# A change to a kernel

A Trainium2 kernel in raw Bass. Each change is traced through the code before it is run; then its result is given, and at the end why.

## The inputs

From the reference program:

~~~python
D_MODEL = 2048
BATCH = 1
SEQ = 256
DEPTH = 1
DEC_BATCH = 8
DEC_SEQ = 1
PAST_LEN = 2048
PAGE_SIZE = 128
N_META = 16
N_HEADS = 8
DK = D_MODEL // 16
DV = D_MODEL // N_HEADS
D_CONV = D_MODEL
CONV_W = 3
D_FF = 11 * D_MODEL // 4
CHUNK = 128
EPS = 1e-6
D_IN_PROJ = 4 * D_CONV + 2 * N_HEADS * DK + 3 * N_HEADS * DV + 2 * N_HEADS
kernel_name = 'hybrid_shortconv_mlstm_decoder_step'
_drawn_inputs = setup_inputs
def setup_inputs(seed: int = 0) -> dict:
    key = jax.random.key(seed)
    ks = jax.random.split(key, 20)
    def nrm(k, shape, scale):
        return jax.random.normal(k, shape, jnp.float32) * scale
    return {
        'x_prompt': nrm(ks[0], (BATCH, SEQ, D_MODEL), 1.0),
        'x_sample': nrm(ks[1], (DEC_BATCH, DEC_SEQ, D_MODEL), 1.0),
        'state_mlstm_C': nrm(ks[2], (DEPTH, DEC_BATCH, N_HEADS, DK, DV), DK ** -0.5),
        'state_mlstm_n': nrm(ks[3], (DEPTH, DEC_BATCH, N_HEADS, DK), DK ** -0.5),
        'state_mlstm_m': nrm(ks[4], (DEPTH, DEC_BATCH, N_HEADS), 1.0),
        'state_shortconv': nrm(ks[5], (DEPTH, DEC_BATCH, CONV_W - 1, D_CONV), 0.5),
        'state_ffnconv': nrm(ks[6], (DEPTH, DEC_BATCH, CONV_W - 1, 2 * D_FF), 0.5),
        'meta_tokens': nrm(ks[7], (N_META, D_MODEL), 1.0),
        'norm1_g': 1.0 + nrm(ks[8], (DEPTH, D_MODEL), 0.02),
        'w_in': nrm(ks[9], (DEPTH, D_MODEL, D_IN_PROJ), D_MODEL ** -0.5),
        'b_if': jnp.concatenate([nrm(ks[10], (DEPTH, N_HEADS), 0.1),
                                 3.0 + nrm(ks[11], (DEPTH, N_HEADS), 0.5)], axis=-1),
        'w_shortconv': nrm(ks[12], (DEPTH, CONV_W, D_CONV), CONV_W ** -0.5),
        'w_out': nrm(ks[13], (DEPTH, D_MODEL, D_MODEL), D_MODEL ** -0.5),
        'norm2_g': 1.0 + nrm(ks[14], (DEPTH, D_MODEL), 0.02),
        'w_up': nrm(ks[15], (DEPTH, D_MODEL, 2 * D_FF), D_MODEL ** -0.5),
        'w_ffconv': nrm(ks[16], (DEPTH, CONV_W, 2 * D_FF), CONV_W ** -0.5),
        'w_down': nrm(ks[17], (DEPTH, D_FF, D_MODEL), D_FF ** -0.5),
        'norm_f_g': 1.0 + nrm(ks[18], (D_MODEL,), 0.02),
    }
def setup_inputs(seed=0):
    import zlib
    import numpy as np
    out = dict(_drawn_inputs(seed))
    spreads = {}
    factors = {'norm2_g': 2.904, 'norm_f_g': 2.826}
    for name, (base, spread) in spreads.items():
        noise = np.random.default_rng([zlib.crc32(name.encode()), seed]).standard_normal(out[name].shape)
        drawn = base * np.exp(spread * noise) if base else spread * noise
        out[name] = __import__('jax').numpy.asarray(drawn.astype(out[name].dtype))
    for name, factor in factors.items():
        out[name] = (out[name] * factor).astype(out[name].dtype)
    return out
~~~

## The kernel

This version passes the check below. Parts that the changes do not touch are left out, as marked.

~~~python
import numpy as np
import concourse.bass as bass
from concourse import mybir
from contextlib import ExitStack
def hybrid_decoder_step(nc, ins, outs, scratch_rows, scratch_v, scratch_q):
    f32, f32r = mybir.dt.float32, mybir.dt.float32r
    ALU, ACT = mybir.AluOpType, mybir.ActivationFunctionType
    (x_prompt, x_sample, state_C, state_n, state_m, state_sconv, state_fconv, meta, norm1_g,
     w_in, b_if, w_sconv, w_out, norm2_g, w_up, w_fconv, w_down, norm_f_g) = ins
    (y_prompt, y_sample, p_C, p_n, p_m, p_sconv, p_fconv,
     s_C, s_n, s_m, s_sconv, s_fconv) = outs
    P = 128
    D = w_in.shape[1]
# ... lines 14 to 16 left out
    H = state_C.shape[2]
    DK, DV = state_C.shape[3], state_C.shape[4]
# ... lines 19 to 21 left out
    KT = D // P
    FT = DFF // P
    TP = NMETA + SEQ
    NT = TP + NS
    CW = w_sconv.shape[1]
    C0 = NMETA - 2 * (CW - 1)
    M0 = NMETA - (CW - 1)
    NCU = NT - C0
    NM = NT - M0
    PM = TP - M0
    NF = NT - NMETA
    T2 = TP - 2 * P
    TL = NT - 2 * P
    NLAST = CW - 1 + NS
    OU, OC, OB = 0, D, 2 * D
    OQ = 3 * D
    OK = OQ + H * DK
    OV = OK + H * DK
# ... lines 40 to 43 left out
    GS = P // NS
    JG = DK // GS
    QC = DV + 8
    PB = 6 * KT + CW * 2 * FT + 8
    KU = 8
    RING = 4
# ... lines 50 to 63 left out
    Q1, Q2 = P - M0, 2 * P - M0
    W1 = PM
    W2 = W1 + PM - Q1
    WG = W2 + T2
# ... lines 68 to 73 stand in the diff
            return ctx.enter_context(nc.sbuf_tensor(name, shape, dt))
        def sem(name):
            return ctx.enter_context(nc.semaphore(name))
        xres = sb("xres", [P, KT, NT])
        xh = sb("xh", [P, KT, NT], f32r)
        xl = sb("xl", [P, KT, NT], f32r)
        w_raw = sb("w_raw", [P, RING, KU * P])
        w_hi = sb("w_hi", [P, RING, KU * P], f32r)
        w_lo = sb("w_lo", [P, RING, KU * P], f32r)
        ident = sb("ident", [P, P])
        ones = sb("ones", [P, P])
        vecs = sb("vecs", [P, 6 * KT + CW * 2 * FT])
        rbc = sb("rbc", [P, NT])
# ... lines 87 to 102 left out
        cursor = [0]
        def at(name, shape, dt=f32):
            size = int(np.prod(shape[1:])) * 4
            size = (size + 31) // 32 * 32
            t = nc.alloc_sbuf_tensor_at(name, shape, dt, offset=base + cursor[0])
            cursor[0] += size
            assert cursor[0] <= REGION, (name, cursor[0])
            return t
        mh = at("mh", [P, KT, NM], f32r)
        ml = at("ml", [P, KT, NM], f32r)
        c_st = at("c_st", [P, NS, DV])
        sample_0 = cursor[0]
        vg = at("vg", [P, DV])
        qkd_g = at("qkd_g", [P, 3 * JG])
        sacc = at("sacc", [P, 2, DV])
        qkd24 = at("qkd24", [3 * NS, DK])
        qkd = at("qkd", [P, NS, 3])
        kv = at("kv", [P, 2, DV])
        assert cursor[0] <= sample_0 + NS * DV * 4
# ... lines 122 to 130 stand in the diff
        arg = at("arg", [P, WN])
        wx_0 = cursor[0]
        p_lo = at("p_lo", [P, NM], f32r)
        cursor[0] = wx_0
# ... lines 135 to 141 left out
        pc = at("pc", [P, DV + 1])
        v24 = at("v24", [3 * NS, DV])
# ... lines 144 to 159 left out
        cursor[0] = 0
        x_tok = at("x_tok", [P, 3, D])
        var_rows = at("var_rows", [6 * KT, P])
# ... lines 163 to 170 stand in the diff
        ssq = at("ssq", [P, 3])
        rms = at("rms", [P, 3])
        msq = at("msq", [P, 3])
        rtok = at("rtok", [P, 3])
        assert cursor[0] <= 2 * KT * NM * 4
        cursor[0] = 2 * KT * NM * 4
# ... lines 177 to 179 left out
        gw = at("gw", [P, KT, 2 * H])
        gex = at("gex", [GR, NT])
        assert cursor[0] <= 2 * KT * NM * 4 + 2 * NS * DV * 4
        cursor[0] = 2 * KT * NM * 4 + 2 * NS * DV * 4 + 22 * 1024
        sq_junk = at("sq_junk", [P, D])
        cursor[0] = 2 * KT * NM * 4 + 2 * NS * DV * 4 + 30 * 1024
        diag = at("diag", [P, 3, P])
        gz = at("gz", [GR, NT])
        gabs = at("gabs", [GR, NT])
# ... lines 189 to 199 left out
        cursor[0] = 2 * KT * NM * 4
# ... lines 201 to 218 left out
        cursor[0] = 0
        hl = at("hl", [P, FC, NF], f32r)
        cursor[0] = hh_b
        hh = at("hh", [P, FC, NF], f32r)
        yt = at("yt", [P, 2, D])
        cursor[0] = FC * NF * 4
        ys = at("ys", [NS, D])
        cursor[0] = cursor_co
        uo = at("uo", [2 * FT, NLAST, P])
        bank = [ctx.enter_context(nc.psum_tensor(f"strip{i}", [P, 512], f32)) for i in range(RING)]
        aux = [ctx.enter_context(nc.psum_tensor(f"aux{i}", [P, 512], f32)) for i in range(4)]
        unit_landed = [sem(f"unit_landed{i}") for i in range(RING)]
        hi_done = sem("hi_done")
        lo_done = sem("lo_done")
        unit_used = sem("unit_used")
        evacuated = sem("evacuated")
        norm_in, params_in, states_in, gates_in = sem("norm_in"), sem("params_in"), sem("states_in"), sem("gates_in")
        x_in = [sem(f"x_in{q}") for q in range(4)]
        ends_in = sem("ends_in")
        first_lo, mp_done, bias_done = sem("first_lo"), sem("mp_done"), sem("bias_done")
# ... lines 239 to 241 left out
        x_turned, x_copied, x_kept, xh_done, xl_done = (
            sem("x_turned"), sem("x_copied"), sem("x_kept"), sem("xh_done"), sem("xl_done"))
        gw_split, gz_done, scale_done, msq_clear, bias_in = (
            sem("gw_split"), sem("gz_done"), sem("scale_done"), sem("msq_clear"), sem("bias_in"))
        ssq_done, ms_done, rms_done, rtok_done, diag_done = (
            sem("ssq_done"), sem("ms_done"), sem("rms_done"), sem("rtok_done"), sem("diag_done"))
        r_spread, r_done = sem("r_spread"), sem("r_done")
        f_turned, g_step, g_act = sem("f_turned"), sem("g_step"), sem("g_act")
# ... lines 250 to 252 left out
        c_first_in = sem("c_first_in")
        c_in, c_stored, vs_stored, vb_in, pc_stored = (
            sem("c_in"), sem("c_stored"), sem("vs_stored"), sem("vb_in"), sem("pc_stored"))
# ... lines 256 to 265 left out
        dec_done, kv_ready, c_updated, sacc_step = sem("dec_done"), sem("kv_ready"), sem("c_updated"), sem("sacc_step")
# ... lines 267 to 275 left out
            sem("fconv_step"), sem("sig_f"), sem("gg_done"), sem("hid_done"), sem("hid_split"))
        x3_step, y_turned, y_copied, ssqf_done, rf_step, rf_root, y_done, y1_done = (
            sem("x3_step"), sem("y_turned"), sem("y_copied"), sem("ssqf_done"), sem("rf_step"),
# ... lines 279 to 285 stand in the diff
        def out_of(s):
            return s + 1 + RING
        def col(c, j):
            return vecs[:, bass.ds(c * KT + j, 1)]
        @block.sync
        def _(sp):
# ... lines 292 to 294 left out
            sp.sem_inc(lo_done, RING)
            def load_x(q):
                for j, a, b, src in x_t:
                    c = slice(q * D // 4, (q + 1) * D // 4)
                    sp.dma_start(x_tok[a:b, j, c], src[:, c]).then_inc(x_in[q], 16)
            def load(u, slot, src, kk):
                sp.wait_ge(lo_done, u + 1)
                sp.dma_start(w_raw[:, slot, 0:kk * P].rearrange("p (k n) -> p k n", k=kk),
                             src).then_inc(unit_landed[slot], 16)
            w_in_v = w_in[0].rearrange("(k p) n -> p k n", p=P)
# ... lines 305 to 307 left out
            def load_strip(u, i, view, c):
                for h in range(2):
                    load(u + h, (i + h) % RING, view[:, h * KU:(h + 1) * KU, bass.ds(c, P)], KU)
            def front(n):
                for s, c in enumerate((OQ + n * DK, OK + n * DK, OV + n * DV, OV + n * DV + P)):
                    load_strip(n * HEAD_U + 2 * s, 2 * s, w_in_v, c)
# ... lines 314 to 329 stand in the diff
                sp.dma_start(var_rows[3 * KT:6 * KT, :], w_sconv[0].rearrange("c (j p) -> (c j) p", p=P))\
                 .then_inc(params_in, 16)
                sp.dma_start(wf_rows[:, :, :], w_fconv[0].rearrange("c (f p) -> f c p", p=P)).then_inc(params_in, 16)
                sp.wait_ge(const_done, 6)
                sp.dma_start(sc_rows[:, :, :], state_sconv[0].rearrange("b t (j p) -> (b t j) p", p=P)
                            .rearrange("(h r) p -> r h p", h=2)).then_inc(states_in, 16)
                sp.dma_start(n_rows[:, :], state_n[0].rearrange("b h k -> (b h) k")).then_inc(states_in, 16)
# ... lines 337 to 344 stand in the diff
                        load_strip(n * HEAD_U + 8 + 12 * jj + 2 * s, 2 * s, w_in_v, n * DV + o + jj * P)
            first_front()
            with sp.Fori(0, H - 1) as n:
# ... lines 348 to 350 left out
            with sp.Fori(0, KT // 4) as i:
                for q in range(4):
                    load_strip(i * 8 + (U_B + 2 * q), 2 * q, w_out_v, i * (4 * P) + q * P)
            for c in range(CH):
                u0 = U_C + c * U_CH
                with sp.Fori(1, FC // 2 + 1) as i:
# ... lines 357 to 366 left out
            for i, (t, h) in enumerate(((0, 0), (0, 1), (0, 2), (1, 2), (0, 3))):
                c = slice(h * D // 4, (h + 1) * D // 4)
                sp.wait_ge(y_done, i + 1)
                sp.dma_start(y_prompt[0, t * P:(t + 1) * P, c], yt[:, t, c]).then_inc(stored, 16)
            sp.wait_ge(y_done, 6)
            sp.dma_start(y_sample[:, 0, :], ys[:, :]).then_inc(stored, 16)
        @block.gpsimd
        def _(g):
            g.memset(ident[:, :], 0.0).then_inc(const_done, 1)
            g.memset(ones[:, :], 1.0).then_inc(const_done, 1)
            g.wait_ge(const_done, 2)
            g.affine_select(out=ident[:, :], in_=ident[:, :], compare_op=ALU.not_equal, fill=1.0,
                            base=0, pattern=[[-1, P]], channel_multiplier=1).then_inc(const_done, 1)
            g.memset(acc[:, :], 0.0).then_inc(const_done, 1)
            g.memset(msq[:, :], 1.0).then_inc(msq_clear, 1)
# ... lines 382 to 409 stand in the diff
            g.memset(arg[:, :], 0.0).then_inc(const_done, 1)
            g.memset(pt[:, :], 0.0).then_inc(const_done, 1)
            g.memset(v_tok[:, 0:2, :], 1.0).then_inc(const_done, 1)
# ... lines 413 to 415 left out
            g.memset(v_tok[0:T2, 2, DV:DV + 1], 1.0).then_inc(const_done, 1)
            for c0, q0, s0, nr, nq in ((0, M0, 0, P, PM), (W1, P, P, P, PM - Q1), (W2, 2 * P, 2 * P, T2, T2)):
                g.affine_select(out=mask[0:nr, c0:c0 + nq], in_=mask[0:nr, c0:c0 + nq], compare_op=ALU.is_ge,
# ... lines 419 to 422 left out
            def spread(lo, n):
# ... lines 424 to 428 left out
            g.tensor_tensor(pre_s[:, :, :], pre_s[:, :, :], ts, ALU.add).then_inc(pre_step, 1)
            def conv_state():
# ... lines 431 to 437 left out
                g.tensor_tensor(pre_f[:, :, :], pre_f[:, :, :], tmp_f[:, :, :], ALU.add).then_inc(pre_step, 1)
            dec = rb[:, R_DEC:R_DEC + NS]
            def back(n, first=False):
# ... lines 441 to 453 left out
                g.tensor_tensor(qkd[:, :, 1], k_t[:, TP:NT], wsc[:, :], ALU.mult).then_inc(qkd_done, 1)
# ... lines 455 to 458 left out
                g.tensor_tensor(sn[:, :], sn[:, :], qkd[:, :, 1], ALU.add).then_inc(sn_done, 1)
# ... lines 460 to 465 left out
                for jj in range(2):
# ... lines 467 to 470 left out
                    if jj == 0:
                        ps = n * PST
                        g.wait_ge(p_done, n + 1)
                        g.tensor_tensor(wx[:, Q1:PM], pt[:, Q1:PM], pt[:, W1:W2], ALU.add).then_inc(psum_step, 1)
# ... lines 475 to 477 left out
                        g.tensor_tensor(wx[:, Q2:PM], wx[:, Q2:PM], pt[:, W2:WG], ALU.add).then_inc(psum_step, 1)
                        g.wait_ge(psum_step, ps + 4)
                        g.tensor_tensor(p_hi[:, :], wx[:, 0:NM], ones[:, 0:1].broadcast_to([P, NM]), ALU.mult).then_inc(psum_step, 1)
# ... lines 481 to 501 stand in the diff
                    g.tensor_tensor(a_gated[:, :], bs[:, :], cv[:, :], ALU.mult).then_inc(a_done, 1)
                    g.wait_ge(a_done, j + 1)
                    g.wait_ge(sig_a, j + 1)
# ... lines 505 to 509 left out
                    g.wait_ge(h_step, n * HST + HST)
                    g.wait_ge(hs_step, n + 1)
                    g.tensor_tensor(so[:, :], so[:, :], h_t[:, jj, :], ALU.mult).then_inc(b_done, 1)
                    g.wait_ge(ag_done, j + 1)
# ... lines 514 to 519 stand in the diff
            with g.Fori(0, KT) as m:
                g.wait_ge(sq_done, m + 2)
                g.wait_ge(acc_done, m + 1)
                g.tensor_tensor(acc[:, :], acc[:, :], sqs[:, :], ALU.add).then_inc(acc_done, 1)
# ... lines 524 to 533 left out
            with g.Fori(KT, 2 * KT - 1) as m:
                g.wait_ge(sq_done, m + 2)
                g.wait_ge(acc_done, m + 1)
                g.tensor_tensor(acc[:, 0:NF], acc[:, 0:NF], sqs[:, 0:NF], ALU.add).then_inc(acc_done, 1)
        @block.scalar
        def _(act):
            def split_hi(u, slot, n16):
                act.wait_ge(unit_landed[slot], n16)
                act.wait_ge(unit_used, u + 1)
                act.activation(w_hi[:, slot, :], w_raw[:, slot, :], ACT.Copy).then_inc(hi_done, 1)
            def step(n, per, base_u, i):
                u4 = n * per + (base_u + i + RING)
                split_hi(u4, i % RING, n * (16 * per // RING) + 16 * ((base_u + i) // RING + 2))
            act.dma_start(var_rows[0:KT, :], norm1_g[0].rearrange("(j p) -> j p", p=P)).then_inc(norm_in, 16)
            act.dma_start(x_tok[0:NMETA, 0, :], meta).then_inc(ends_in, 16)
            act.dma_start(x_tok[T2:TL, 2, :], x_sample[:, 0, :]).then_inc(ends_in, 16)
            act.wait_ge(norm_turned, 1)
            act.activation(vecs[:, 0:KT], aux[0][:, 0:KT], ACT.Copy).then_inc(copied, 1)
# ... lines 552 to 564 stand in the diff
                    act.wait_ge(ssq_done, j)
                act.activation(sq_junk[0:r, :], x_tok[0:r, j, :], ACT.Square, accum_out=ssq[0:r, j:j + 1])\
                 .then_inc(ssq_done, 1)
            act.wait_ge(const_done, 5)
            act.activation(scale_t[:, :], ones[:, 0:NS], ACT.Copy, scale=KSCALE).then_inc(scale_done, 1)
            act.wait_ge(ends_in, 16 * 2)
            for q in range(4):
                act.wait_ge(x_in[q], 16 * 3)
            for j in range(3):
                squares(j)
            state_C_v = state_C[0].rearrange("b h (g j) v -> h g b (j v)", j=JG)
            s_C_v = s_C[0].rearrange("b h (g j) v -> h g b (j v)", j=JG)
# ... lines 577 to 583 stand in the diff
                        act.wait_ge(params_turned, 1)
                        act.activation(vecs[:, KT:], aux[0][:, KT:6 * KT + CW * 2 * FT], ACT.Copy).then_inc(copied, 1)
                        act.activation(b_col[:, :], aux[0][0:GR, PB:PB + 1], ACT.Copy).then_inc(bias_done, 1)
                        act.activation(mp[:, :], aux[0][0:H, PB + 8:PB + 8 + NS], ACT.Copy).then_inc(mp_done, 1)
# ... lines 588 to 596 stand in the diff
                            act.wait_ge(f_turned, 2 + t)
                            act.activation(fct[:, :, :, :].rearrange("p b t f -> p (b t f)")[:, 512 * t:512 * t + 512],
                                           aux[2 + t][:, :], ACT.Copy).then_inc(copied, 1)
                        act.wait_ge(f_turned, 4)
                        act.activation(fct[:, :, :, :].rearrange("p b t f -> p (b t f)")[:, 1024:11 * P],
                                       aux[0][:, 0:3 * P], ACT.Copy).then_inc(copied, 1)
                    if first and i == 6:
# ... lines 604 to 607 left out
                    if not first and i == 2:
                        act.wait_ge(c_updated, n * (JG // 2))
                        act.wait_ge(c_stored, n * 16)
                        act.dma_start(c_st[:, :, :].rearrange("p j v -> p (j v)"), state_C_v[n]).then_inc(c_in, 16)
# ... lines 612 to 626 left out
            def back(n, first=False, last=False):
                j0 = n * 2
                s0 = n * 16
                for i in range(8, HEAD_U):
                    step(n, HEAD_U, 0, i)
                    if i == 9:
# ... lines 633 to 635 left out
                        act.activation(v24[:, :], aux[2][0:T2 + NS, 2 * P:2 * P + DV], ACT.Copy).then_inc(vs_done, 1)
                        if not first:
                            act.wait_ge(qkd_turned, n + 1)
                            act.activation(qkd24[:, :], aux[3][0:3 * NS, QC:QC + P], ACT.Copy).then_inc(vs_done, 1)
# ... lines 640 to 643 left out
                        for t in range(2):
                            act.activation(kg[:, t, :], aux[2][:, t * P:(t + 1) * P], ACT.Copy, scale=g3[:, t:t + 1])
                        act.activation(v_tok[0:T2, 2, 0:DV], aux[2][0:T2, 2 * P:2 * P + DV], ACT.Copy)
                        act.activation(kg[0:T2, 2, :], aux[3][0:T2, 0:P], ACT.Copy, scale=g3[0:T2, 2:3])\
                         .then_inc(kv_done, 1)
                        if first:
                            store_v(n)
                    if i == 11 and first:
                        act.wait_ge(qkd_turned, n + 1)
                        act.activation(qkd24[:, :], aux[3][0:3 * NS, QC:QC + P], ACT.Copy).then_inc(vs_done, 1)
                        store_q(n)
                    if i == (12 if first else 11):
                        act.wait_ge(vs_stored, n * 32 + 32)
                        if first:
# ... lines 658 to 663 stand in the diff
                        act.activation(pc[:, :], aux[3][:, 0:DV + 1], ACT.Copy).then_inc(pc_done, 1)
                        act.wait_ge(pc_done, n + 1)
                        act.dma_start(p_C[0, 0].rearrange("h k v -> h k v")[n], pc[:, 0:DV]).then_inc(pc_stored, 16)
                    for jj in range(2):
# ... lines 668 to 676 left out
                    if i == 22:
                        act.wait_ge(c_updated, n * (JG // 2) + JG // 2)
                        act.dma_start(s_C_v[n], c_st[:, :, :].rearrange("p j v -> p (j v)")).then_inc(c_stored, 16)
# ... lines 680 to 692 left out
            def square_into(m, src):
                act.wait_ge(acc_done, m + 1)
                act.activation(sqs[:, 0:src.shape[1]], src, ACT.Square).then_inc(sq_done, 1)
# ... lines 696 to 765 left out
            for i, h in enumerate((0, 1, 3)):
# ... lines 767 to 769 left out
                src = yt[:, 1, c] if h < 3 else aux[1][:, :]
                act.activation(yt[:, 1, c], src, ACT.Copy, scale=rf[:, 1:2]).then_inc(y1_done, 1)
# ... lines 772 to 775 left out
            act.wait_ge(moved, 16 * 2)
            act.wait_ge(stored, 16 * (2 + 4 + 4 + 1))
        @block.vector
        def _(v):
            def split_lo(u, slot):
                v.wait_ge(hi_done, u + 1)
                v.tensor_tensor(w_lo[:, slot, :], w_raw[:, slot, :], w_hi[:, slot, :].bitcast(f32),
                                ALU.subtract).then_inc(lo_done, 1)
            def step(n, per, base_u, i):
                split_lo(n * per + (base_u + i + RING), i % RING)
            def take(u, b, out, c0, width):
                v.wait_ge(unit_used, used(u))
                v.tensor_tensor(out, bank[b][:, 0:width], rbc[:, c0:c0 + width], ALU.mult).then_inc(evacuated, 1)
            def refine(r, c, root, mean, out, done, d0):
                v.reciprocal(out[0:r, c], root[0:r, c]).then_inc(done, 1)
                v.wait_ge(done, d0 + 1)
                v.tensor_tensor(root[0:r, c], out[0:r, c], out[0:r, c], ALU.mult).then_inc(done, 1)
                v.wait_ge(done, d0 + 2)
                v.scalar_tensor_tensor(out=root[0:r, c], in0=root[0:r, c], scalar=-0.5, in1=mean[0:r, c],
                                       op0=ALU.mult, op1=ALU.mult).then_inc(done, 1)
                v.wait_ge(done, d0 + 3)
                v.scalar_tensor_tensor(out=out[0:r, c], in0=root[0:r, c], scalar=1.5, in1=out[0:r, c],
                                       op0=ALU.add, op1=ALU.mult).then_inc(done, 1)
            v.sem_inc(evacuated, RING)
            v.wait_ge(const_done, 3)
            v.tensor_reduce(sel[:, :], ident[:, :].rearrange("p (g b) -> p b g", b=NS), mybir.AxisListType.X, ALU.add)\
# ... lines 802 to 846 stand in the diff
                    if first and i == 4:
                        v.wait_ge(g_act, 1)
                        v.tensor_scalar(gex[GF:GR, :], gex[GF:GR, :], 1.0, None, ALU.add).then_inc(g_step, 1)
                        v.wait_ge(g_act, 2)
                        v.scalar_tensor_tensor(out=lf[:, :], in0=gz[GF:GR, :], scalar=0.0, in1=gabs[GF:GR, :],
                                               op0=ALU.min, op1=ALU.subtract).then_inc(s_step, 1)
                        v.wait_ge(s_step, 1)
                        v.tensor_tensor_scan(bcum[:, :], ones_row[:, :], lf[:, 0:TP], 0.0, ALU.mult, ALU.add)\
                         .then_inc(s_step, 1)
                        v.wait_ge(s_step, 2)
                        v.tensor_tensor(a_row[:, :], ig[:, 0:TP], bcum[:, :], ALU.subtract).then_inc(s_step, 1)
# ... lines 858 to 861 left out
                        v.tensor_tensor(lf_m[:, :], lf[:, TP:NT], mp[:, :], ALU.add).then_inc(s_step, 1)
                        v.wait_ge(s_step, 5)
                        v.tensor_scalar(rows[:, 0:PM], a_max[:, M0:TP], -1.0, None, ALU.mult).then_inc(s_step, 1)
                        v.tensor_tensor(m_row[:, :], bcum[:, :], a_max[:, :], ALU.add).then_inc(s_step, 1)
                        v.tensor_tensor(m_last[:, 0:NS], lf_m[:, :], ig[:, TP:NT], ALU.max).then_inc(s_step, 1)
# ... lines 867 to 889 left out
            def back(n):
# ... lines 891 to 893 left out
                last = {9: (us, C0, NCU), 11: (cgs, C0, NCU), 13: (bs, M0, NM), 15: (ga, M0, NM), 17: (go, M0, NM),
                        19: (gb, M0, NM)}
                for i in range(8, HEAD_U):
                    k = 8 + (i - 8) % 12
                    if k in last:
                        out, c0, width = last[k]
# ... lines 900 to 931 left out
                    if 15 <= i < 19:
                        jp = i - 15
# ... lines 934 to 1080 left out
            for j, b in enumerate((aux[3], bank[0], bank[1])):
                r = P if j < 2 else NS
                v.tensor_scalar(rfm[0:r, j:j + 1], b[0:r, 0:1], 1.0 / D, EPS, ALU.mult, ALU.add).then_inc(rf_step, 1)
# ... lines 1084 to 1096 left out
        def _(pe):
            def turn(out, in_, k):
                return pe.transpose(out, in_, ident[0:k, 0:k])
            pe.sem_inc(unit_used, RING)
            pe.wait_ge(const_done, 3)
            pe.wait_ge(const_done, 4)
            def warm(count):
                for _ in range(count):
                    pe.matmul(aux[1][:, 0:NM], ones[:, :], acc[:, :], start=True, stop=True)
            warm(5)
# ... lines 1107 to 1121 stand in the diff
                    if k % KU == 0:
                        pe.wait_ge(hi_done, 1 + s + 2 * (k // KU))
# ... lines 1124 to 1165 stand in the diff
            for t in range(CW):
                c = 6 * KT + t * 2 * FT
                turn(aux[0][:, c:c + 2 * FT], wf_rows[:, t, :], 2 * FT)
            pe.wait_ge(bias_in, 16 * 2)
            pe.wait_ge(states_in, 48)
            turn(aux[0][0:GR, PB:PB + 1], b_row[:, :], 1)
            turn(aux[0][0:H, PB + 8:PB + 8 + NS], m_rows[:, :], NS).then_inc(params_turned, 1)
            for t in range(2):
                turn(aux[2][:, t * P:(t + 1) * P], sc_rows[:, t, :], P)
            turn(aux[2][:, 2 * P:2 * P + NS * H], n_rows[:, :], NS * H).then_inc(f_turned, 1)
            def unit(u, slot, b, k0, kk, rh, rl, c0, c1, first, last, waits=(), frees=1):
                pe.wait_ge(hi_done, u + 1)
                for k in range(kk):
                    for at_k, sm, value in waits:
                        if at_k == k:
                            pe.wait_ge(sm, value)
# ... lines 1182 to 1185 left out
                pe.wait_ge(lo_done, u + 1 + RING)
                for k in range(kk):
                    w = slice(k * P, (k + 1) * P)
                    mm = pe.matmul(bank[b][:, 0:c1 - c0], w_lo[:, slot, w], rh[:, k0 + k, c0:c1],
                                   start=False, stop=(last and k == kk - 1))
                if frees:
                    mm.then_inc(unit_used, frees)
            def strip(s, u, i, b, rh, rl, c0, c1, need=(), between=None):
                for h in range(2):
                    if h == 1 and between is not None:
                        between()
                    waits = [(k - h * KU, sm, x) for k, sm, x in need if k // KU == h]
# ... lines 1198 to 1205 left out
            def spread_r():
                pe.wait_ge(diag_done, 3)
                for j in range(3):
                    r = P if j < 2 else TL
                    mm = pe.matmul(aux[3][:, j * P:j * P + r], ones[0:r, :], diag[0:r, j, 0:r], start=True, stop=True)
                mm.then_inc(r_spread, 1)
            def front(n, first=False):
                for s in range(4):
# ... lines 1214 to 1216 left out
                    if first and s == 2:
# ... lines 1218 to 1220 left out
                        for t in range(8):
                            mm = turn(aux[2 + t // 4][:, (t % 4) * P:(t % 4 + 1) * P], fc_rows[:, t, :], P)
                            if t % 4 == 3:
                                mm.then_inc(f_turned, 1)
                        for t in range(3):
                            mm = turn(aux[0][:, t * P:(t + 1) * P], fc_rows[:, 8 + t, :], P)
                        mm.then_inc(f_turned, 1)
                    if first and s == 3:
                        pe.wait_ge(r_done, 1)
                        pe.wait_ge(s_step, 3)
                        for j in range(3):
                            r = P if j < 2 else T2
                            mm = turn(aux[1][0:r, j * H:(j + 1) * H], a_row[:, j * P:j * P + r], H)
                        mm.then_inc(a_turned, 1)
            def back(n):
                for s in range(4, 16):
                    wide = (s - 4) % 6 < 2
                    mix_strip(n, s, C0 if wide else M0, NT)
                    if s == 4:
                        pe.wait_ge(evacuated, out_of(n * 16 + 3))
                        for c0, k0, nr, q0, nq in ((0, 0, P, 0, PM), (W1, P, P, Q1, PM - Q1), (W2, 2 * P, T2, Q2, T2)):
                            mm = pe.matmul(aux[0][0:nr, c0:c0 + nq], k_t[:, k0:k0 + nr], q_t[:, q0:q0 + nq],
# ... lines 1243 to 1260 left out
                    if s == 6:
# ... lines 1262 to 1267 left out
                        for t in range(3):
                            mm = pe.matmul(aux[3][:, 0:DV + 1], kg[:, t, :], v_tok[:, t, :], start=(t == 0), stop=(t == 2))
# ... lines 1270 to 1274 left out
                    if s == 10:
                        pe.wait_ge(sel_done, 1)
                        pe.wait_ge(sacc_step, (n + 1) * (JG + 1))
                        for w in range(2):
                            mm = pe.matmul(aux[0][:, PM + w * NS:PM + (w + 1) * NS], sacc[:, 0, w * P:(w + 1) * P],
# ... lines 1280 to 1346 left out
            for m in range(KT):
                free = (evacuated, s1 + m + 2) if m < RING - 1 else (x3_step, 2 * (m + 1 - RING) + 1)
                down_strip(1, m // 4, m % 4, hid_need if m == 0 else (), free)
                if m == 0:
                    pe.wait_ge(last_copied, 2)
                    for t in range(NLAST):
                        mm = turn(aux[t // 4][0:2 * FT, (t % 4) * P:(t % 4 + 1) * P], up_last[:, t, :], P)
# ... lines 1354 to 1357 left out
            def sums(squares, first, last):
                for j, b in enumerate((aux[3], bank[0], bank[1])):
                    r = P if j < 2 else NS
                    mm = pe.matmul(b[0:r, 0:1], squares[:, j * P:j * P + r], ones[:, 0:1], start=first, stop=last)
# ... lines 1362 to 1394 left out
~~~

## The check

Each version is built for the chip and then run in the instruction-level simulator with its race detector on. The run must end, and the outputs must be finite and agree with the reference within bounds. A version can fail by a data race, a semaphore race, a deadlock, NaN or inf, wrong values, a read of memory that it has not written, or a refusal by the build. The simulator fills memory that was never written with NaN and refuses most reads of bytes that still belong to an earlier tile. The race detector takes semaphore waits and drains, with what follows from them, as order. Queue order serves between TensorE's matmuls and transposes, except in the row-tile case below; on another engine it does not order a compute instruction's write after an earlier compute instruction's read, whatever the distance. It also counts as data races, when nothing orders them, two engines on one PSUM bank and 32-partition quadrant, reads included; two matmuls from different row tiles of one tiling mode into one bank and quadrant; and two Pool instructions in which different Q7 cores both read or both write the same 16 partitions, the cores being counted from each operand's start partition. A wait on an engine's compute instruction covers its earlier compute instructions. Most reads of SBUF or PSUM bytes last written under another tensor's name are refused, padding included.

## Change 1, to the kernel above

~~~diff
--- before.py
+++ after.py
@@ -68,6 +68,8 @@
     WN = WG + 3
     GF = 32
     GR = GF + H
+    GL = 2 * GF
+    GM = GL + GR
     ctx = ExitStack()
     with ctx:
         def sb(name, shape, dt=f32):
@@ -122,9 +124,14 @@
         cursor[0] = sample_0 + NS * DV * 4
         q_t = at("q_t", [P, NM])
         k_t = at("k_t", [P, NT])
+        v_0 = cursor[0]
+        gws = at("gws", [P, KT, GM], f32r)
+        gws_end = cursor[0]
+        cursor[0] = v_0
         v_t = at("v_t", [P, 2, NT])
         v_tok = at("v_tok", [P, 3, DV + 1])
         kg = at("kg", [P, 3, DK])
+        assert gws_end <= cursor[0]
         arg_0 = cursor[0]
         p_hi = at("p_hi", [P, NM], f32r)
         cursor[0] = arg_0
@@ -163,8 +170,6 @@
         wf_rows = at("wf_rows", [2 * FT, CW, P])
         sc_rows = at("sc_rows", [P, 2, P])
         n_rows = at("n_rows", [NS * H, P])
-        gwh = at("gwh", [P, KT, GR], f32r)
-        gwl = at("gwl", [P, KT, GR], f32r)
         b_col = at("b_col", [GR, 1])
         b_row = at("b_row", [1, GR])
         m_rows = at("m_rows", [NS, H])
@@ -279,7 +284,7 @@
             sem("rf_root"), sem("y_done"), sem("y1_done"))
         up_turned, up_copied = sem("up_turned"), sem("up_copied")
         last_stored, moved, stored = sem("last_stored"), sem("moved"), sem("stored")
-        x_bank = (bank[2], bank[3], aux[2], aux[3])
+        x_bank = (bank[2], bank[3], aux[2], aux[3], aux[0], aux[1])
         block = ctx.enter_context(nc.Block())
         def used(u):
             return u + 1 + RING
@@ -314,16 +319,21 @@
             def first_front():
                 def first_unit(s, h, c):
                     load(2 * s + h, 2 * s + h, w_in_v[:, h * KU:(h + 1) * KU, c:c + P], KU)
+                def third_unit(slot, c, h, done, value):
+                    sp.wait_ge(done, value)
+                    sp.dma_start(w_raw[:, slot, :].rearrange("p (k n) -> p k n", k=KU),
+                                 w_in_v[:, h * KU:(h + 1) * KU, c:c + P]).then_inc(unit_landed[slot], 16)
                 load_x(0)
                 first_unit(0, 0, OQ)
                 load_x(1)
                 first_unit(1, 0, OK)
                 load_x(2)
+                first_unit(0, 1, OQ)
                 load_x(3)
-                first_unit(0, 1, OQ)
                 first_unit(1, 1, OK)
                 sp.dma_start(gw[:, :, :], w_in[0].rearrange("(k p) n -> p k n", p=P)[:, :, OIF:OIF + 2 * H])\
                  .then_inc(gates_in, 16)
+                third_unit(0, OV, 0, first_lo, 1)
                 for c, src in ((1, norm2_g[0]), (2, norm_f_g)):
                     sp.dma_start(var_rows[c * KT:(c + 1) * KT, :], src.rearrange("(j p) -> j p", p=P))\
                      .then_inc(params_in, 16)
@@ -337,8 +347,9 @@
                 sp.dma_start(m_rows[:, :], state_m[0]).then_inc(states_in, 16)
                 for c in range(2):
                     sp.dma_start(b_row[:, c * GF:c * GF + H], b_if[:, c * H:(c + 1) * H]).then_inc(bias_in, 16)
-                for s, c in enumerate((OV, OV + P)):
-                    load_strip(2 * (s + 2), 2 * (s + 2), w_in_v, c)
+                third_unit(2, OV + P, 0, first_lo, 2)
+                third_unit(1, OV, 1, lo_done, RING + 2)
+                third_unit(3, OV + P, 1, lo_done, RING + 4)
             def back(n):
                 for jj in range(2):
                     for s, o in enumerate((OU, OC, OB, OGA, OO, OGB)):
@@ -382,28 +393,28 @@
             g.memset(b_row[:, :], 0.0).then_inc(const_done, 1)
             g.memset(a3[:, :, :], 0.0).then_inc(const_done, 1)
             g.memset(ones_row[:, :], 1.0).then_inc(const_done, 1)
-            g.memset(gwh[:, :, :].bitcast(f32), 0.0).then_inc(gw_split, 1)
-            g.memset(gwl[:, :, :].bitcast(f32), 0.0).then_inc(gw_split, 1)
+            g.memset(gws[:, :, :].bitcast(f32), 0.0).then_inc(gw_split, 1)
             for i, u in enumerate((0, 2)):
                 g.wait_ge(hi_done, i + 1)
                 g.tensor_tensor(w_lo[:, u, :], w_raw[:, u, :], w_hi[:, u, :].bitcast(f32), ALU.subtract)\
                  .then_inc(first_lo, 1)
+            g.wait_ge(hi_done, 3)
+            g.tensor_tensor(w_lo[:, 1, :], w_raw[:, 1, :], w_hi[:, 1, :].bitcast(f32), ALU.subtract)\
+             .then_inc(lo_done, 2)
             g.wait_ge(gates_in, 16)
-            g.wait_ge(gw_split, 2)
+            g.wait_ge(gw_split, 1)
             for c in (0, 1):
                 o = c * GF
-                g.tensor_scalar(gwh[:, :, o:o + H], gw[:, :, c * H:(c + 1) * H], 1.0, None, ALU.mult)\
+                g.tensor_scalar(gws[:, :, o:o + H], gw[:, :, c * H:(c + 1) * H], 1.0, None, ALU.mult)\
                  .then_inc(gw_split, 1)
-            g.wait_ge(gw_split, 4)
+            g.wait_ge(gw_split, 3)
             for c in (0, 1):
                 o = c * GF
-                g.tensor_tensor(gwl[:, :, o:o + H], gw[:, :, c * H:(c + 1) * H], gwh[:, :, o:o + H].bitcast(f32),
-                                ALU.subtract).then_inc(gw_split, 1)
+                g.tensor_tensor(gws[:, :, GL + o:GL + o + H], gw[:, :, c * H:(c + 1) * H],
+                                gws[:, :, o:o + H].bitcast(f32), ALU.subtract).then_inc(gw_split, 1)
             g.wait_ge(x_in[3], 16 * 3)
             g.dma_start(fc_rows[:, :, :], state_fconv[0].rearrange("b t (f p) -> (b t f) p", p=P)
                         .rearrange("(h r) p -> r h p", r=P)).then_inc(fconv_in, 16)
-            g.dma_start(s_sconv[0, :, 0, :], state_sconv[0, :, 1, :]).then_inc(moved, 16)
-            g.dma_start(s_fconv[0, :, 0, :], state_fconv[0, :, 1, :]).then_inc(moved, 16)
             g.wait_ge(gz_done, 1)
             g.wait_ge(scale_done, 1)
             g.memset(mask[:, :], 1.0).then_inc(const_done, 1)
@@ -481,21 +492,16 @@
                         g.wait_ge(psum_step, ps + 5)
                         g.tensor_tensor(p_lo[:, :], wx[:, 0:NM], p_hi[:, :].bitcast(f32), ALU.subtract).then_inc(psum_step, 1)
                         g.wait_ge(vb_in, n * 32 + 32)
-                        if first:
-                            g.wait_ge(c_first_in, 16)
-                        else:
-                            g.wait_ge(c_in, n * 16)
-                        dec_p = qkd_g[:, 2 * JG:2 * JG + 1].unsqueeze(2).broadcast_to([P, 2, DV])
                         for jp in range(JG // 2):
                             kw_p = qkd_g[:, JG + 2 * jp:JG + 2 * jp + 2]
                             if jp > 0:
                                 g.wait_ge(c_updated, n * (JG // 2) + jp)
                             c_p = c_st[:, 2 * jp:2 * jp + 2, :]
-                            g.tensor_tensor(c_p, c_p, dec_p, ALU.mult).then_inc(dec_done, 1)
                             g.tensor_tensor(kv[:, :, :], vg[:, :].unsqueeze(1).broadcast_to([P, 2, DV]),
                                             kw_p.unsqueeze(2).broadcast_to([P, 2, DV]), ALU.mult).then_inc(kv_ready, 1)
                             g.wait_ge(kv_ready, n * (JG // 2) + (jp + 1))
-                            g.wait_ge(dec_done, n * (JG // 2) + (jp + 1))
+                            if jp == 0:
+                                g.wait_ge(dec_done, n + 1)
                             g.tensor_tensor(c_p, c_p, kv[:, :, :], ALU.add).then_inc(c_updated, 1)
                     g.wait_ge(evacuated, out_of(s + 2))
                     g.wait_ge(conv_step, j * 5 + 5)
@@ -514,6 +520,8 @@
                     g.wait_ge(b_done, j + 1)
                     g.tensor_tensor(mx[:, :], a_gated[:, :], so[:, :], ALU.add).then_inc(mixed, 1)
             back(0, first=True)
+            g.dma_start(s_sconv[0, :, 0, :], state_sconv[0, :, 1, :]).then_inc(moved, 16)
+            g.dma_start(s_fconv[0, :, 0, :], state_fconv[0, :, 1, :]).then_inc(moved, 16)
             with g.Fori(1, H) as n:
                 back(n)
             g.sem_inc(acc_done, 1)
@@ -552,13 +560,13 @@
             act.wait_ge(copied, 1)
             for k in range(KT):
                 act.wait_ge(x_turned, k + 1)
-                act.activation(xh[:, k, :], x_bank[k % 4][:, 0:NT], ACT.Copy, scale=vecs[:, k:k + 1])\
+                act.activation(xh[:, k, :], x_bank[k % 6][:, 0:NT], ACT.Copy, scale=vecs[:, k:k + 1])\
                  .then_inc(xh_done, 1)
                 if k % 2 == 1:
-                    act.activation(xres[:, k, :], x_bank[k % 4][:, 0:NT], ACT.Copy).then_inc(x_copied, 1)
+                    act.activation(xres[:, k, :], x_bank[k % 6][:, 0:NT], ACT.Copy).then_inc(x_copied, 1)
                 if k % 4 == 3:
-                    u = (0, 2, 1, 3)[k // 4]
-                    split_hi(u, u, 16)
+                    for u in ((0,), (2, 1), (3,), ())[k // 4]:
+                        split_hi(u, u, 16)
             def squares(j):
                 r = P if j < 2 else TL
                 if j > 0:
@@ -577,7 +585,7 @@
             def front(n, first=False):
                 for i in range(8):
                     step(n, HEAD_U, 0, i)
-                    if first and i == 1:
+                    if first and i == 0:
                         act.wait_ge(ms_done, 2)
                         act.activation(rms[:, :], msq[:, :], ACT.Sqrt).then_inc(rms_done, 1)
                     if first and i == 2:
@@ -588,9 +596,9 @@
                         act.wait_ge(f_turned, 1)
                         act.activation(scn[:, :], aux[2][:, 0:2 * P + NS * H], ACT.Copy).then_inc(copied, 1)
                     if first and i == 4:
-                        act.wait_ge(g_step, 3)
+                        act.wait_ge(g_step, 5)
                         act.activation(gex[GF:GR, :], gabs[GF:GR, :], ACT.Exp).then_inc(g_act, 1)
-                        act.wait_ge(g_step, 4)
+                        act.wait_ge(g_step, 6)
                         act.activation(gabs[GF:GR, :], gex[GF:GR, :], ACT.Ln).then_inc(g_act, 1)
                     if first and i == 6:
                         for t in range(2):
@@ -658,6 +666,14 @@
                             act.wait_ge(pre_step, 6)
                         act.dma_start(qkd_g[:, :], scratch_q_r[n]).then_inc(vb_in, 16)
                         act.dma_start(vg[:, :], scratch_v_r[n]).then_inc(vb_in, 16)
+                    if i == (14 if first else 13):
+                        act.wait_ge(vb_in, n * 32 + 32)
+                        if first:
+                            act.wait_ge(c_first_in, 16)
+                        else:
+                            act.wait_ge(c_in, n * 16)
+                        act.activation(c_st[:, :, :], c_st[:, :, :], ACT.Copy, scale=qkd_g[:, 2 * JG:2 * JG + 1])\
+                           .then_inc(dec_done, 1)
                     if i == 14:
                         act.wait_ge(pc_stored, n * 16)
                         act.wait_ge(cn_done, n + 1)
@@ -802,45 +818,49 @@
              .then_inc(sel_done, 1)
             for k in range(KT):
                 v.wait_ge(xh_done, k + 1)
-                if k % 2 == 0:
-                    v.tensor_copy(xres[:, k, :], x_bank[k % 4][:, 0:NT]).then_inc(x_kept, 1)
-                    v.wait_ge(x_kept, k // 2 + 1)
-                else:
-                    v.wait_ge(x_copied, k // 2 + 1)
-                v.scalar_tensor_tensor(out=xl[:, k, :], in0=xres[:, k, :], scalar=vecs[:, k:k + 1],
+                v.scalar_tensor_tensor(out=xl[:, k, :], in0=x_bank[k % 6][:, 0:NT], scalar=vecs[:, k:k + 1],
                                        in1=xh[:, k, :].bitcast(f32), op0=ALU.mult, op1=ALU.subtract)\
                                         .then_inc(xl_done, 1)
-            for i, u in enumerate((1, 3)):
-                v.wait_ge(first_lo, i + 1)
-                v.wait_ge(hi_done, i + 3)
-                v.tensor_tensor(w_lo[:, u, :], w_raw[:, u, :], w_hi[:, u, :].bitcast(f32), ALU.subtract)\
-                 .then_inc(lo_done, 2)
+                if k % 2 == 0:
+                    v.tensor_copy(xres[:, k, :], x_bank[k % 6][:, 0:NT]).then_inc(x_kept, 1)
+            v.wait_ge(hi_done, 4)
+            v.wait_ge(first_lo, 2)
+            v.wait_ge(lo_done, RING + 2)
+            v.tensor_tensor(w_lo[:, 3, :], w_raw[:, 3, :], w_hi[:, 3, :].bitcast(f32), ALU.subtract)\
+             .then_inc(lo_done, 2)
             v.wait_ge(ssq_done, 3)
             v.wait_ge(msq_clear, 1)
             v.tensor_scalar(msq[:, 0:2], ssq[:, 0:2], 1.0 / D, EPS, ALU.mult, ALU.add).then_inc(ms_done, 1)
             v.tensor_scalar(msq[0:TL, 2:3], ssq[0:TL, 2:3], 1.0 / D, EPS, ALU.mult, ALU.add).then_inc(ms_done, 1)
-            v.wait_ge(rms_done, 1)
-            refine(P, slice(0, 3), rms, msq, rtok, rtok_done, 0)
-            v.wait_ge(rtok_done, 4)
-            for j in range(3):
-                r = P if j < 2 else TL
-                v.tensor_scalar(diag[0:r, j, :], ident[0:r, :], rtok[0:r, j:j + 1], None, ALU.mult)\
-                 .then_inc(diag_done, 1)
+            def norm_rows():
+                v.wait_ge(rms_done, 1)
+                refine(P, slice(0, 3), rms, msq, rtok, rtok_done, 0)
+                v.wait_ge(rtok_done, 4)
+                for j in range(3):
+                    r = P if j < 2 else TL
+                    v.tensor_scalar(diag[0:r, j, :], ident[0:r, :], rtok[0:r, j:j + 1], None, ALU.mult)\
+                     .then_inc(diag_done, 1)
             def front(n, first=False):
                 u0 = n * HEAD_U
                 s0 = n * 16
                 for i in range(8):
                     step(n, HEAD_U, 0, i)
+                    if first and i == 0:
+                        norm_rows()
                     if first and i == 3:
+                        v.wait_ge(gz_done, 1)
+                        v.tensor_copy(gabs[:, :], aux[1][GL:GM, 0:NT]).then_inc(g_step, 1)
+                        v.wait_ge(g_step, 1)
+                        v.tensor_tensor(gz[:, :], aux[1][0:GR, 0:NT], gabs[:, :], ALU.add).then_inc(g_step, 1)
                         v.wait_ge(r_spread, 1)
                         v.tensor_copy(rbc[:, :], aux[3][:, 0:NT]).then_inc(r_done, 1)
                         v.wait_ge(r_done, 1)
-                        v.wait_ge(gz_done, 1)
-                        v.tensor_tensor(gz[:, :], aux[1][0:GR, 0:NT], rbc[0:GR, :], ALU.mult).then_inc(g_step, 1)
+                        v.wait_ge(g_step, 2)
+                        v.tensor_tensor(gz[:, :], gz[:, :], rbc[0:GR, :], ALU.mult).then_inc(g_step, 1)
                         v.wait_ge(bias_done, 1)
-                        v.wait_ge(g_step, 1)
+                        v.wait_ge(g_step, 3)
                         v.tensor_scalar(gz[:, :], gz[:, :], b_col[:, :], None, ALU.add).then_inc(g_step, 1)
-                        v.wait_ge(g_step, 2)
+                        v.wait_ge(g_step, 4)
                         v.scalar_tensor_tensor(out=gabs[GF:GR, :], in0=gz[GF:GR, :], scalar=-1.0, in1=gz[GF:GR, :],
                                                op0=ALU.mult, op1=ALU.min).then_inc(g_step, 1)
                         take(u0 + 1, 0, q_t[:, :], M0, NM)
@@ -1107,15 +1127,29 @@
             pe.wait_ge(norm_in, 16)
             turn(aux[0][:, 0:KT], var_rows[0:KT, :], KT).then_inc(norm_turned, 1)
             def turn_x(lo, hi):
-                for k in range(lo, hi):
-                    if k % 4 == 0:
-                        pe.wait_ge(x_in[k // 4], 16 * 3)
-                    if k >= 4:
-                        pe.wait_ge(xl_done, k - 3)
-                    for j in range(3):
-                        r = P if j < 2 else TL
-                        mm = turn(x_bank[k % 4][:, j * P:j * P + r], x_tok[0:r, j, k * P:(k + 1) * P], r)
-                    mm.then_inc(x_turned, 1)
+                pe.wait_ge(x_in[lo // 4], 16 * 3)
+                if lo > 0:
+                    free = hi - len(x_bank)
+                    pe.wait_ge(xl_done, free)
+                    pe.wait_ge(x_kept, (free + 1) // 2)
+                    pe.wait_ge(x_copied, free // 2)
+                def part(k, j):
+                    n = P if j < 2 else TL
+                    return turn(x_bank[k % 6][:, j * P:j * P + n], x_tok[0:n, j, k * P:(k + 1) * P], n)
+                if lo == 0:
+                    for k in range(lo, hi):
+                        part(k, 1)
+                    pe.wait_ge(ends_in, 16 * 2)
+                    for k in range(lo, hi):
+                        part(k, 0)
+                    for k in range(lo, hi):
+                        part(k, 2).then_inc(x_turned, 1)
+                else:
+                    for k in range(lo, hi):
+                        part(k, 2)
+                    for k in range(lo, hi):
+                        part(k, 0)
+                        part(k, 1).then_inc(x_turned, 1)
             def first_hi(s, lo, hi):
                 c0 = M0 if s == 0 else 0
                 for k in range(lo, hi):
@@ -1124,42 +1158,48 @@
                     pe.wait_ge(xl_done, k + 1)
                     w = slice(k % KU * P, (k % KU + 1) * P)
                     for t, xt in enumerate((xh, xl)):
-                        pe.matmul(bank[s][:, 0:NT - c0], w_hi[:, 2 * s + k // KU, w], xt[:, k, c0:NT],
-                                  start=(k == 0 and t == 0), stop=False)
-            def first_lo_part(s, h):
+                        mm = pe.matmul(bank[s][:, 0:NT - c0], w_hi[:, 2 * s + k // KU, w], xt[:, k, c0:NT],
+                                       start=(k == 0 and t == 0), stop=False)
+                return mm
+            def first_lo_part(s, lo, hi, last=False):
                 c0 = M0 if s == 0 else 0
+                h = lo // KU
                 if h == 0:
                     pe.wait_ge(first_lo, s + 1)
                 else:
                     pe.wait_ge(lo_done, RING + 2 * (s + 1))
-                for k in range(KU):
-                    mm = pe.matmul(bank[s][:, 0:NT - c0], w_lo[:, 2 * s + h, k * P:(k + 1) * P], xh[:, h * KU + k, c0:NT],
-                                   start=False, stop=(h == 1 and k == KU - 1))
+                for k in range(lo, hi):
+                    pe.wait_ge(xh_done, k + 1)
+                    mm = pe.matmul(bank[s][:, 0:NT - c0], w_lo[:, 2 * s + h, (k - h * KU) * P:(k - h * KU + 1) * P],
+                                   xh[:, k, c0:NT], start=False, stop=(last and k == KT - 1))
                 return mm
             def gates(lo, hi):
                 for k in range(lo, hi):
-                    for t, (wt, xt) in enumerate(((gwh, xh), (gwh, xl), (gwl, xh))):
-                        mm = pe.matmul(aux[1][0:GR, 0:NT], wt[:, k, :], xt[:, k, :], start=(k == 0 and t == 0),
-                                       stop=(k == KT - 1 and t == 2))
+                    for t, xt in enumerate((xh, xl)):
+                        mm = pe.matmul(aux[1][0:GM, 0:NT], gws[:, k, :], xt[:, k, :], start=(k == 0 and t == 0),
+                                       stop=(k == KT - 1 and t == 1))
                 return mm
-            pe.wait_ge(ends_in, 16 * 2)
-            for k in range(4):
-                turn_x(k, k + 1)
-                warm(1)
-            warm(3)
+            turn_x(0, 4)
+            warm(6)
             first_hi(0, 0, 4)
             turn_x(4, 8)
+            first_lo_part(0, 0, 4)
             first_hi(0, 4, 8)
-            first_lo_part(0, 0).then_inc(unit_used, 1)
+            first_lo_part(0, 4, 8).then_inc(unit_used, 1)
             first_hi(1, 0, 8)
             turn_x(8, 12)
-            first_lo_part(1, 0)
+            first_lo_part(1, 0, 8)
             turn_x(12, 16)
-            first_hi(0, 8, 16)
-            first_lo_part(0, 1).then_inc(unit_used, 2)
-            first_hi(1, 8, 16)
-            first_lo_part(1, 1).then_inc(unit_used, 1)
-            pe.wait_ge(gw_split, 6)
+            first_hi(0, 8, 12)
+            first_lo_part(0, 8, 12)
+            first_hi(1, 8, 12)
+            first_hi(0, 12, 16)
+            first_lo_part(0, 12, 16, True).then_inc(unit_used, 2)
+            first_hi(1, 12, 16)
+            first_lo_part(1, 8, 16, True).then_inc(unit_used, 1)
+            pe.wait_ge(x_kept, KT // 2)
+            pe.wait_ge(x_copied, KT // 2)
+            pe.wait_ge(gw_split, 5)
             gates(0, KT).then_inc(gz_done, 1)
             pe.wait_ge(params_in, 16 * 4)
             turn(aux[0][:, 0:6 * KT], var_rows[:, :], 6 * KT)
~~~

### Trace

1. Hunks in order.
   - Constants GL=64, GM=104.
   - New `gws` laid over `v_t`/`v_tok`/`kg`; `gwh`, `gwl` removed.
   - `x_bank` grows to six banks by adding aux[0] and aux[1].
   - Sync: order of loads, with `third_unit` for the V strips.
   - Pool: `gws` split with `gw_split` counts, `w_lo` slot 1 moved to Pool, `moved` DMAs delayed, decay multiply removed.
   - Scalar: `k % 6`, order of `split_hi`, `rms` at i==0, `g_step` values, decay of `c_st`.
   - Vector: `xl` read from PSUM, `x_kept` after it, `w_lo` slot 3, `norm_rows`, gate sums.
   - Tensor: `turn_x`, `first_hi`, `first_lo_part`, `gates`.

2. Space of `gws`. KT=16, GM=104, so 16·104·4 = 6656 bytes. `v_t` is 2·280·4 = 2240, `v_tok` 3084 padded to 3104, `kg` 1536, in all 6880, so the new assert holds. Does a later owner write too early? The printed `v_tok` memset follows `g.wait_ge(gz_done, 1)` on Pool, and `gz_done` comes from the last matmul that reads `gws`. Vector waits for `gz_done` at i==3. The unit at v_0 (52640) lies past `gw`, which ends by 50432, and before `sq_junk` at 72960. Lines 413 to 415 are left out, but they stand after the same wait.

3. `gw_split`. The memset gives 1, two scalings give 3, two subtractions give 5; the waits are 1, 3 and 5. The pads 8..31, 40..63 and 72..95 of `gws` stay zero from the memset. All its bytes are written under its own name before the matmuls.

4. Gate arithmetic. `aux[1][0:GM]` has the high weights in rows 0..39 and the low ones in rows 64..103. `gabs` copies rows 64..103, then `gz` adds rows 0..39, one PSUM input in each instruction. `g_step` runs copy 1, add 2, scale 3, bias 4, minimum 5; Scalar waits 5 and then 6 for `gex + 1`. The counts agree.

5. First weight units. Scalar splits 0 at k=3, then 2 and 1 at k=7, then 3 at k=11, so `hi_done` 1,2,3,4 mean units 0,2,1,3. Pool makes lo of 0 and 2 on `first_lo`, then unit 1 after `hi_done` 3, giving `lo_done` RING+2. Vector waits for `lo_done` RING+2 before adding 2 more, which orders the increments. PE waits for RING+2 and RING+4. `third_unit` overwrites slot 0 after `first_lo` 1, slot 2 after 2, slot 1 after RING+2, slot 3 after RING+4. Each wait covers the lo reader, which itself followed the hi reader. `unit_used` totals 1+2+1 = 4 as before, and units 1 and 2 are finished at the +2. No cycle shows here.

6. Does PE overwrite an x bank too early? `turn_x(4, 8)`: free=2, banks 4,5,0,1. Reuse of slots 0,1 needs k=0,1: `xl_done` 2, `x_kept` 1, `x_copied` 1. `turn_x(8, 12)`: free=6, slots 2,3,4,5 last used by k=2..5; waits 6, 3, 3. `turn_x(12, 16)`: free=10, slots 0..3 last used by k=6..9; waits 10, 5, 5. `xl_done` implies `xh_done` through Vector's wait. aux[0] still held the norm transposes, but Scalar copied them before xh. The warm matmuls share TensorE with the k=5 transposes. Before `gates`, PE waits for `x_kept` 8 and `x_copied` 8. Writes against reads are covered.

7. Do the two readers of one x bank overlap? Take k=0. Scalar reads bank[2] for `xh` and increments `xh_done`; Vector waits `xh_done` 1, then reads bank[2] for `xl` and again for `xres`. Scalar does not return to that bank until PE has refilled it. Even k is ordered.

8. Take k=1. Scalar runs `act.activation(xh[:, k, :], x_bank[k % 6][:, 0:NT], ...)`, incrementing `xh_done` to 2, and then, because k is odd, `act.activation(xres[:, k, :], x_bank[k % 6][:, 0:NT], ACT.Copy).then_inc(x_copied, 1)`. Both read bank[3]. Vector waits only `v.wait_ge(xh_done, k + 1)` and then reads `in0=x_bank[k % 6][:, 0:NT]`, again bank[3].
   The removed block held `v.wait_ge(x_copied, k // 2 + 1)` for odd k, and there Vector read `xres` in SBUF.

9. Does another line separate them? Scalar has no wait on `xl_done` between its two activations; `x_turned` 2 had already been met. Vector's wait of `xh_done` 2 covers the first activation and nothing after it. The waits on `x_copied` are on PE and bear only on its later transposes and matmuls. So Scalar's second read and Vector's read of bank[3], all 128 partitions and columns 0..279, are unordered. The Trainium skill's PSUM page states that ScalarE-read with VectorE-read on one bank and quadrant collides, reads included, and the check counts it.
   The middle trip k=5 has the same pair on aux[1], and the last, k=15, on aux[3]. All eight odd k are affected.

10. Remaining places. Decay of `c_st` on Scalar waits for `vb_in` and for `c_first_in` or `c_in`; Pool waits `dec_done` n+1 at jp=0 before adding, and later jp follow on Pool. The scale is a [P,1] SBUF operand. `norm_rows` runs after step 0, `rms` is made by Scalar at i==0 after `ms_done` 2, which Vector issued beforehand. The `moved` DMAs touch no on-chip tile.

11. Weighing. Space, counts, slot reuse and gate rows close. The fault is the odd-k pair: Scalar's `xres` copy and Vector's `xl` read of one PSUM bank with no order between them, first met at k=1 near the start. Both are released by the end of the same `xh` activation, so the conflict is to be expected on any ordinary schedule. The forecast is a data race reported as a PSUM bank conflict.

Verdict before the run: it fails with a data race (chance of passing: 4 in 100).

### Result

The version failed with a data race.

~~~text
PsumBankConflict: PSUM bank conflict (core 0): DVE READ(strip3) and the earlier Activation READ(strip3) both use PSUM bank 3, partitions 0-31, and nothing orders them: the earlier instruction is Activation instruction #7 and engine DVE is only synchronized with Activation instructions through #6.
Prior Instruction I-1305 : ACT Activation out=[dt.float32@xres_set+280:[[4480, 128], [1, 280]]] in=[dt.float32@strip3_set:[[512, 128], [1, 280]], 0, 1, 0] func=ActivationFunctionType.Copy  update:S[x_copied]++1
Current Instruction I-2502 : DVE TensorScalarPtr wait:S[xh_done]>=2 out=[dt.float32r@xl_set+280:[[4480, 128], [1, 280]]] in=[dt.float32@strip3_set:[[512, 128], [1, 280]], dt.float32@vecs_set+1:[[360, 128], [1, 1]], dt.float32@xh_set+280:[[4480, 128], [1, 280]]] op0=AluOpType.mult reverse0=False op1=AluOpType.subtract reverse1=False apply_transpose=False is_tensor_scalar_addr=False is_scalar_tensor_tensor=True is_tensor_tensor_scan=False negate_second_output=False  update:S[xl_done]++1
~~~

## Trying a fix

Steps 8 and 9 found this fault. The message's strip3 is `x_bank[1]`, so it is k=1: I-1305 is the `xres` copy, Activation #7, and I-2502 is Vector's `xl` read, whose `xh_done` wait of 2 reaches only #6. Odd k needs its `x_copied` wait back; no other printed pair slips.

~~~diff
--- before.py
+++ after.py
@@ -819,4 +819,6 @@
             for k in range(KT):
                 v.wait_ge(xh_done, k + 1)
+                if k % 2 == 1:
+                    v.wait_ge(x_copied, k // 2 + 1)
                 v.scalar_tensor_tensor(out=xl[:, k, :], in0=x_bank[k % 6][:, 0:NT], scalar=vecs[:, k:k + 1],
                                        in1=xh[:, k, :].bitcast(f32), op0=ALU.mult, op1=ALU.subtract)\
~~~

For odd k the count k // 2 + 1 is reached by that k's `xres` copy, so both Scalar reads precede Vector's read. Scalar needs nothing from Vector between them, so no cycle arises, and no count changes. PSUM is still the source of `xl`. The first fault stopped the run early, so one in the gates, the first units or the decay could still be hidden; the printed counts there close. Chance of passing: 77 in 100.

The patched version passed the check.

The run confirms that the odd-k `x_copied` wait orders the two reads; the patched version was not run on a chip. The patch cures the fault and keeps `xl` read from PSUM for every k. It gives up the overlap of Vector's odd-k `xl` read with Scalar's `xres` copy. Issuing that copy before the `xh` activation would also do, since `xh_done` would then cover both. No run tested the other hunks alone.

## Why change 1 failed

The deciding rule is that two engines on one PSUM bank and quadrant conflict when nothing orders them, even when both only read. The check states it, and the skill's PSUM page measures it.

Before the change, Vector at odd k waited on `x_copied` and took its input from `xres` in SBUF, so it did not read the x bank at all for those k.

A chip could go wrong where the two reads overlap in time: the page gives error 1004 and mostly wrong data for colliding readers. No run on a chip was made.

The trace in hindsight. Steps 8 and 9 decided it: one set the two reads beside the removed wait, and the other ruled out any other order. The pass of the patched version, which adds only that wait, settles in the simulator the doubts about `gws` placement, unit counts, `turn_x` slot reuse and the `c_st` decay. Step 2 noted left-out lines 413 to 415 but rested on the printed `gz_done` wait.

To carry over. When a change makes one engine read a PSUM bank directly instead of an SBUF copy, check that every access of another engine to the same bank and quadrant, reads included, is ordered before or after the new read. A wait on the first reader instruction does not order a second one that follows it.
